# A change to a kernel

A Trainium2 kernel in raw Bass. Each change is traced through the code before it is run; then its result is given, and at the end why.

## The inputs

From the reference program:

~~~python
D_MODEL = 1024
BATCH = 1
SEQ = 256
DEPTH = 1
CTX_LEN = 256
GRID_W = 64
EPS = 1e-6
HG_HEADS = 4
HG_DK = 128
HG_DV = 128
HG_KDIM = HG_HEADS * HG_DK
HG_WIDTH = HG_HEADS * HG_DV
CHUNK = 32
HY_WIDTH = 512
HY_SHORT = 3
HY_EMB = 33
HY_FILTER_HIDDEN = 64
HY_FILTER_SCALE = 0.05
HY_DECAY_TARGET = 1e-2
HY_FAST_PCT = 0.3
HY_SLOW_PCT = 1.5
SPLIT_POINTS = (HG_KDIM, 2 * HG_KDIM, 3 * HG_KDIM, 3 * HG_KDIM + HG_WIDTH,
                3 * HG_KDIM + 2 * HG_WIDTH, 3 * HG_KDIM + 2 * HG_WIDTH + 3 * HY_WIDTH)
IN_WIDTH = 3 * HG_KDIM + 2 * HG_WIDTH + 3 * HY_WIDTH + 2 * D_MODEL
N_GROUPS = 4
EXPERTS_PER_GROUP = 8
TOP_K = 2
D_EXPERT = 512
F32 = jnp.float32
DEPTH_2 = 2
N_EVEN = (DEPTH_2 + 1) // 2
N_ODD = DEPTH_2 // 2
M_HEADS = 4
M_HEAD_DIM = D_MODEL // M_HEADS
M_WIDTH = M_HEADS * M_HEAD_DIM
M_CHUNK = 128
M_CONV = 3
P_WINDOWS = (2, 4, 8, 16)
P_GROUPS = len(P_WINDOWS)
P_GROUP_DIM = D_MODEL // P_GROUPS
P_WIDTH = P_GROUPS * P_GROUP_DIM
N_GATE = 4 * M_HEADS
def setup_inputs(seed=0):
    out = dict(first_inputs(seed))
    for name, value in second_inputs(seed + 1).items():
        if name != "x":
            out[name + "_2"] = value
    return out
def setup_inputs(seed=0):
    import zlib
    import numpy as np
    out = dict(_drawn_inputs(seed))
    spreads = {}
    factors = {'ctx': 7.865,
     'c_ctx': 8.0,
     'ada_b': 2.954,
     'norm1_g': 3.154,
     'hgrn_lb': 4.976,
     'hgrn_norm_g': 6.464,
     'hy_conv_b': 8.0,
     'hy_filt_b1': 3.851,
     'hy_filt_freq1': 5.291,
     'hy_filt_freq2': 6.272,
     'moe_router_g_b': 8.0,
     'moe_router_e_b': 4.723,
     'b_mod_2': 2.702,
     'g_pre_2': 3.625,
     'g_post_2': 6.809,
     'ab_mnorm_2': 8.0,
     'ab_pool_scale_2': 8.0,
     'c_sink_2': 64.0}
    for name, (base, spread) in spreads.items():
        noise = np.random.default_rng([zlib.crc32(name.encode()), seed]).standard_normal(out[name].shape)
        drawn = base * np.exp(spread * noise) if base else spread * noise
        out[name] = __import__('jax').numpy.asarray(drawn.astype(out[name].dtype))
    for name, factor in factors.items():
        out[name] = (out[name] * factor).astype(out[name].dtype)
    return out
~~~

## The kernel

This version passes the check below. Parts that the changes do not touch are left out, as marked.

~~~python
import functools
from contextlib import ExitStack
import numpy as np
import concourse.bass as bass
from concourse import mybir
F32 = mybir.dt.float32
I32 = mybir.dt.int32
ALU = mybir.AluOpType
ACT = mybir.ActivationFunctionType
AXX = mybir.AxisListType.X
P = 128
D = 1024
DT = D // P
T = 256
TT = T // P
# ... lines 16 to 22 left out
NX = NG * NE
# ... lines 24 to 26 left out
MH, MD = 4, 256
POOLS = (2, 4, 8, 16)
# ... lines 29 to 121 left out
    for n, at in enumerate((0, 64, 32, 96)):
# ... lines 123 to 161 left out
        self.tensor, self.words, self.at = tensor, words, 0
# ... lines 163 to 165 left out
        self.at = mark
    def take(self, *shape):
        n = int(np.prod(shape))
        n_even = n + n % 2
        assert self.at + n_even <= self.words, (self.at, n_even, self.words)
        flat = self.tensor[:, self.at:self.at + n]
        self.at += n_even
        if len(shape) == 1:
            return flat
        names = "abcdef"[:len(shape)]
        spec = f"p ({' '.join(names)}) -> p {' '.join(names)}"
        return flat.rearrange(spec, **{k: v for k, v in zip(names[1:], shape[1:])})
def bc(ap, shape):
    return ap.broadcast_to(shape)
def build(nc, d, out):
    ctx = ExitStack()
    with ctx:
        def sb(name, shape, dt=F32):
            return ctx.enter_context(nc.sbuf_tensor(name, shape, dt))
        def sem(name):
            return ctx.enter_context(nc.semaphore(name))
# ... lines 187 to 196 left out
        X = sb("X", [P, DT, T2])
        H = sb("H", [P, DT, T2])
# ... lines 199 to 207 left out
        WORK = 33300
        work = sb("work", [P, WORK])
        f_slot = [work[:, WORK - (3 + i) * SLOT // 2:WORK - (2 + i) * SLOT // 2] for i in range(4)]
        ar = Arena(work, WORK)
        bank = [ctx.enter_context(nc.psum_tensor(f"bank{i}", [P, 512], F32)) for i in range(8)]
# ... lines 213 to 279 left out
        AB_CTX = (0, 2, 4, 6, 8, 1, 3, 5, 7, 9, 10, 11, 12, 13, 14, 15, 16, 17)
# ... lines 281 to 291 left out
        F_AT = {n: 2 * i + (2 if i >= 12 else 0) for i, n in enumerate(AB_CTX)}
# ... lines 293 to 296 left out
        def chunk_wait(pe, c):
            _, s, turns, _ = chunks[c]
# ... lines 299 to 303 left out
        def load_chunk(sp, c):
            src, s, _, displaced = chunks[c]
# ... lines 306 to 785 left out
        def gla_act(act, chain):
            taken = [0]
            def tiles(n):
                for _ in range(n):
# ... lines 790 to 792 left out
                    if i < 8:
                        nc.scalar.copy(H[:, i, T:T2], b[:, 0:T]).then_inc(proj_out, 1)
                    elif i < 12:
                        if i == 8:
                            act.wait_ge(gq_done, 6)
                        nc.scalar.copy(x0_raw[:, i - 8, :], b[:, 0:T]).then_inc(proj_out, 1)
                    else:
# ... lines 800 to 803 left out
                        nc.scalar.activation(ga[:, n_ga // 8, n_ga % 8, :], b[:, 0:T], ACT.Sigmoid).then_inc(proj_out, 1)
# ... lines 805 to 823 left out
            for n in range(4):
                act.wait_ge(ctxT_mm, n + 1)
                nc.scalar.copy(ctx_rows(n // TT, n % TT), bank[n][:].rearrange("p (a t) -> p a t", a=2)).then_inc(ctxT_out, 1)
# ... lines 827 to 833 left out
            act.dma_start(X[:, :, T:T2], d["ctx_2"]).then_inc(ctx2_in, 16)
            for n in range(4):
                act.wait_ge(kdT_mm, n + 1)
                nc.scalar.copy(kd_rows[:, n // TT, n % TT, :], bank[6 + n % 2][:]).then_inc(kdT_out, 1)
# ... lines 838 to 841 left out
            for t in range(TT):
                act.wait_ge(uT_mm, t + 1)
                nc.scalar.copy(un[:, t, :], bank[U_BANKS[t]][:]).then_inc(uT_out, 1)
# ... lines 845 to 848 left out
            for m in range(4):
                act.wait_ge(u_mm, m + 1)
                nc.scalar.copy(uf[:, m, :], bank[U_BANKS[m]][:]).then_inc(u_out, 1)
# ... lines 852 to 989 left out
        def merge_act(act, chain):
# ... lines 991 to 993 left out
            for k in range(DT):
                act.wait_ge(x1_done, k + 1)
                nc.scalar.activation(H[:, k, 0:T], X[:, k, 0:T], ACT.Square).then_inc(sq_ready, 1)
            std_act(act, T)
        def merge_dve(dve, chain):
# ... lines 999 to 1012 left out
            for j in range(DT):
                dve.wait_ge(wo_mm, j + 1)
                nc.vector.scalar_tensor_tensor(out=X[:, j, 0:T], in0=bank[6 + j % 2][:, 0:T], scalar=mod1[:, 16 + j, 0:1],
                                               in1=X[:, j, 0:T], op0=ALU.mult, op1=ALU.add).then_inc(x1_done, 1)
            norm_inv_dve(dve, T)
        turns = {"pe_a": 0, "act_a": 0, "dve_a": 0, "pe_d": 0, "dve_d": 0, "raw_act": 0, "raw_dve": 0}
        wide_from = {}
        marks = {}
        A_NARROW, D_NARROW, A_WIDE, D_WIDE = (4, 5), (6, 7), (0, 1, 2, 3), (4, 5, 6, 7)
        a_mm, a_out, d_mm, d_out = sem("a_mm"), sem("a_out"), sem("d_mm"), sem("d_out")
# ... lines 1023 to 1032 left out
        def a_turn(pe):
            b, i = turn_bank("pe_a", A_NARROW, A_WIDE)
            n = free_from("pe_a", i, (A_NARROW, A_WIDE))
            if n > 0:
                pe.wait_ge(a_out, n)
            return b
# ... lines 1039 to 1044 left out
        def a_take(act):
            b, i = turn_bank("act_a", A_NARROW, A_WIDE)
            act.wait_ge(a_mm, i + 1)
            return b
        def a_seen(n=1):
            turns["dve_a"] += n
            return turns["dve_a"]
        def d_take(dve):
            b, i = turn_bank("dve_d", D_NARROW, D_WIDE)
            dve.wait_ge(d_mm, i + 1)
            return b
        def weave(a, b, na, nb):
            live = [(a, na), (b, nb)]
            while live:
                for g, n in tuple(live):
                    for _ in range(n):
                        if next(g, "end") == "end":
# ... lines 1062 to 1067 stand in the diff
            for k in range(DT):
                pe.wait_ge(sq_ready, DT * (u - (u > WEIGHTED)) + k + 1)
                for j in range(4):
                    at = s.start + j * 64
                    mm = nc.tensor.matmul(b[32 * j:32 * j + 32, 0:64], ones[:, 0:32], H[:, k, at:at + 64], start=(k == 0), stop=(k == DT - 1), skip_group_check=True)
            mm.then_inc(a_mm, 1)
# ... lines 1074 to 1081 left out
        def norm_std_turn(act):
# ... lines 1083 to 1085 left out
            nc.scalar.activation(rstd[:, u % 2, 0:64], b[:, 0:64], ACT.Sqrt, bias=epsc[:], scale=1.0 / D).then_inc(a_out, 1)
        def norm_inv_turn(dve):
            u = norm_use["dve"]
            norm_use["dve"] += 1
            dve.wait_ge(a_out, a_seen())
# ... lines 1091 to 1096 left out
        NPOOL = len(POOLS)
        ORDER = ((2, 3, 0, 1), (3, 2, 1, 0))
        Q, K, V, O, Z, PU, PG, OUT = (0, 1), (2, 3), (4, 5), (6, 7), (8, 9), (10, 11), (12, 13), (14, 15, 16, 17)
# ... lines 1100 to 1105 left out
        class Mixer:
            def __init__(self, hf, wide):
# ... lines 1108 to 1111 left out
                pairs = 2 if wide else 1
                self.qk = [ar.take(8, T) for _ in range(pairs)] * (2 // pairs)
                self.m_kv, self.m_kv_end = ar.mark() - 8 * T, ar.mark()
                self.va = [ar.take(TT, 2, MD + 1) for _ in range(pairs)] * (2 // pairs)
                m_hn = ar.mark()
                self.hn = [ar.take(TT, 2 * MD) for _ in range(pairs)] * (2 // pairs)
                self.kw = ar.take(2, TT, MD)
                self.m_kw_end = ar.mark()
                self.t1, self.t2 = ar.take(2, MD + 1), ar.take(2, MD + 1)
                self.raw = ar.take(2, 2, T + 2)
# ... lines 1122 to 1127 stand in the diff
                if not wide:
                    ar.to(m)
                self.pp = ar.take(DT, ROWP)
                self.pone, self.pcum = ar.take(2 * ROWP), ar.take(2 * ROWP)
                self.pm = ar.take(NPOOL, 2, T)
                self.yp = ar.take(DT, T)
                if wide:
                    self.pool_w, self.pool_inv = ar.take(2 * NPOOL, MD), ar.take(NPOOL, T)
                    sil = ar.take(2, 512)
                    self.yo = self.qk[0]
# ... lines 1138 to 1148 left out
            def t2_no(self, h, step, dr):
                return 16 * self.hf + 4 * h + 2 * step + dr + 1
# ... lines 1151 to 1158 left out
        def w_wait(pe, m, n):
            if m.hf == 0:
                for i in (F_AT[n], F_AT[n] + 1):
                    pe.wait_ge(f_in[i % NF], 16 * (i // NF + 1))
            else:
                chunk_wait(pe, X_AT[n])
        def w_done(m, n):
            if m.hf == 1:
                last_use[X_AT[n]] = (a_mm, turns["pe_a"])
# ... lines 1168 to 1178 left out
        def f_next(act, m, i):
            if m.hf == 0:
                for j in (i + NF, i + NF + 1):
                    if j < N_F:
                        f_load(act, j)
        def w_k(m, n, k, a, b):
            if m.hf == 0:
                return f_slot[(F_AT[n] + k // 4) % NF][:, (k % 4) * 512 + a:(k % 4) * 512 + b]
            return slot_k(X_AT[n], k, a, b)
# ... lines 1188 to 1191 left out
        def gates_pe(pe, m):
# ... lines 1193 to 1196 left out
            mm.then_inc(a_mm, 1)
        def tiles_pe(pe, m, n, split=True):
            w_wait(pe, m, n)
            for pair in range(2):
# ... lines 1201 to 1207 left out
                mm.then_inc(a_mm, 1)
# ... lines 1209 to 1211 left out
        def rows_pe(pe, m, n):
            w_wait(pe, m, n)
            for t in range(TT):
                b = a_turn(pe)
                at = m.s.start + t * P
                for k in range(DT):
                    mm = nc.tensor.matmul(b[:], H[:, k, at:at + P], w_k(m, n, k, 0, 512), start=(k == 0), stop=(k == DT - 1))
                    if k == 3:
                        yield
                mm.then_inc(a_mm, 1)
# ... lines 1222 to 1227 stand in the diff
            for q, src in enumerate((m.gt[3], m.gt[5], m.gt[6], m.gt[7])):
                for c in range(TT):
# ... lines 1230 to 1239 left out
        def mlstm_pe(pe, m, h):
            hp, hl = divmod(h, 2)
            qk, va = m.qk[hp], m.va[hp]
            b = d_turn(pe)
            for dr in range(2):
                r = 32 * dr + h
                mm = nc.tensor.matmul(b[:, dr * T:(dr + 1) * T], bc(ident[0:64, r:r + 1], [64, P]), m.negM[0:64, :], start=True, stop=True, skip_group_check=True)
            mm.then_inc(d_mm, 1)
            b = d_turn(pe)
            pe.wait_ge(raw_done, 8 * m.hf + 4 * hp + 4)
            for c in range(TT):
                s = slice(c * P, (c + 1) * P)
                for j in range(2):
                    mm = nc.tensor.matmul(b[:, s], qk[:, 4 + 2 * hl + j, s], qk[:, 2 * hl + j, s], start=(j == 0), stop=(j == 1), skip_group_check=True)
            mm.then_inc(d_mm, 1)
            b = a_turn(pe)
            for c in range(TT):
                for j in range(2):
                    mm = nc.tensor.transpose(b[:, (2 * c + j) * P:(2 * c + j + 1) * P], qk[:, 4 + 2 * hl + j, c * P:(c + 1) * P], ident[:])
            mm.then_inc(a_mm, 1)
            kw_at = turns["pe_a"]
            yield
            for step in range(2):
                for dr in range(2):
                    c = step if dr == 0 else 1 - step
                    s = slice(c * P, (c + 1) * P)
                    pe.wait_ge(s_done, 4 * m.hf + h + 1)
                    pe.wait_ge(a_out, kw_at)
                    b = d_turn(pe)
                    nc.tensor.matmul(b[:, 0:MD + 1], m.xe[:, dr, s], va[:, c, hl, :], start=True, stop=True).then_inc(d_mm, 1)
                    if m.has_cross(step):
                        pe.wait_ge(cst_done, m.cst_before(h, step, dr))
                        b = a_turn(pe)
                        for j in range(2):
                            mm = nc.tensor.matmul(b[:, 0:MD + 1], qk[:, 2 * hl + j, s], cst[:, h, dr, j, :], start=(j == 0), stop=(j == 1))
                        mm.then_inc(a_mm, 1)
                    yield
                    if m.has_update(step):
                        for j in range(2):
                            b = d_turn(pe)
                            nc.tensor.matmul(b[:, 0:MD + 1], m.kw[:, dr, c, j * P:(j + 1) * P], va[:, c, hl, :], start=True, stop=True).then_inc(d_mm, 1)
                        yield
# ... lines 1282 to 1290 left out
        def pool_pe(pe, m):
# ... lines 1292 to 1297 left out
            for g in range(NPOOL):
                pe.wait_ge(pm_done, NPOOL * m.hf + g + 1)
# ... lines 1300 to 1305 left out
        def out_pe(pe, m):
            for r in range(4):
                w_wait(pe, m, OUT[r])
# ... lines 1309 to 1320 left out
                mm.then_inc(a_mm, 1)
# ... lines 1322 to 1328 left out
        def tiles_act(act, m, n, take, split=True):
# ... lines 1330 to 1337 left out
        def raw_act(act, m, b, pair):
# ... lines 1339 to 1343 left out
            nc.scalar.copy(m.raw[:, i % 2, :, 1:T + 1], b[:].rearrange("p (j t) -> p j t", j=2)).then_inc(a_out, 1)
        def va_act(act, m, hp):
            for t in range(TT):
# ... lines 1347 to 1350 left out
                if hp == 1:
                    act.wait_ge(hn_done, m.t2_no(1, 1, 1))
                nc.scalar.copy(m.va[hp][:, t, :, 0:MD], b[:].rearrange("p (h e) -> p h e", h=2)).then_inc(a_out, 1)
                yield
        def gate_in_act(act, m):
            b = a_take(act)
            nc.scalar.activation(m.gt[0], b[:, 0:T], ACT.Identity, bias=vec("gb")).then_inc(a_out, 1)
# ... lines 1358 to 1367 left out
        def mlstm_act(act, m, h):
            act.wait_ge(xa_done, 4 * m.hf + h + 1)
            for dr in range(2):
                for c in range(TT):
                    s = slice(c * P, (c + 1) * P)
                    ins = nc.scalar.activation(m.xe[:, dr, s], m.xe[:, dr, s], ACT.Exp, bias=mcols[:, 0, m.cg(c), dr, h:h + 1])
            ins.then_inc(xe_done, 1)
            b = a_take(act)
            if h:
                act.wait_ge(cst_done, m.cst_no(h - 1, 1 if m.hf == 0 else 0, 1, 1))
            if h == 2:
                act.wait_ge(z_mul, 8 * m.hf + 4)
            for c in range(TT):
                for dr in range(2):
                    ins = nc.scalar.activation(m.kw[:, dr, c, :], b[:, c * MD:(c + 1) * MD], ACT.Copy, scale=mcols[:, 3, m.cg(c), dr, h:h + 1])
            ins.then_inc(a_out, 1)
            yield
            for step in range(2):
                for dr in range(2):
                    c = step if dr == 0 else 1 - step
                    if m.has_cross(step):
                        b = a_take(act)
                        no = m.t2_no(h, step, dr) - 2
                        if no > 16 * m.hf:
                            act.wait_ge(t2_done, no)
                        nc.scalar.activation(m.t1[:, dr, :], b[:, 0:MD + 1], ACT.Copy, scale=mcols[:, 1, m.cg(c), dr, h:h + 1]).then_inc(a_out, 1)
                    yield
                    if m.has_update(step):
                        yield
        def o_act(act, m, hp):
            for t in range(TT):
                yield
                b = a_take(act)
                if t == 1:
                    f_next(act, m, F_AT[O[hp]])
                if t == 0:
                    act.wait_ge(cst_done, m.cst_no(2 * hp + 1, 1 if m.hf == 0 else 0, 1, 1))
                else:
# ... lines 1406 to 1411 stand in the diff
                if t:
                    act.wait_ge(o_sq, 4 * m.hf + 2 * hp + 1)
                for hl in range(2):
                    ins = nc.scalar.activation(m.so[:, hl * MD:(hl + 1) * MD], m.hn[hp][:, t, hl * MD:(hl + 1) * MD], ACT.Square, accum_out=m.ss[:, 2 * t + hl:2 * t + hl + 1])
                ins.then_inc(o_sq, 1)
                if t == 1:
                    act.wait_ge(o_sq, 4 * m.hf + 2 * hp + 2)
                    nc.scalar.activation(m.ss, m.ss, ACT.Sqrt, bias=epsc[:], scale=1.0 / MD).then_inc(o_std, 1)
                yield
                b = a_take(act)
# ... lines 1422 to 1425 left out
                nc.scalar.activation(m.sz, b[:], ACT.Silu).then_inc(a_out, 1)
                yield
        def pp_act(act, m, b, g):
            act.wait_ge(pads_ready, m.hf + 2)
            nc.scalar.copy(m.pp[:, 2 * g:2 * g + 2, LP:LP + T], b[:].rearrange("p (j t) -> p j t", j=2)).then_inc(a_out, 1)
        def sil_act(act, m, b, g):
# ... lines 1432 to 1435 left out
            nc.scalar.activation(m.sil[g % 2], b[:], ACT.Silu).then_inc(a_out, 1)
# ... lines 1437 to 1440 left out
        def out_act(act, m):
            for r in range(4):
# ... lines 1443 to 1447 left out
                if r == 0 and m.hf == 0:
                    act.wait_ge(pm_done, NPOOL)
                halves = b[:].rearrange("p (j t) -> p j t", j=2)
                nc.scalar.activation(H[:, 2 * r:2 * r + 2, m.s], halves, ACT.Square).then_inc(sq_ready, 2)
                nc.scalar.copy(m.yo[:, 2 * r:2 * r + 2, :], halves).then_inc(a_out, 1)
# ... lines 1453 to 1457 left out
        def next_squares_act(act, m, ready, count):
            for k in range(DT):
                act.wait_ge(ready, count + k + 1)
                nc.scalar.activation(H[:, k, m.s], X[:, k, m.s], ACT.Square).then_inc(sq_ready, 1)
        def next_act(act, m, mod, at_shift):
            norm_std_turn(act)
            yield
            for k in range(DT):
                mod_use["act"] += 1
                act.wait_ge(scaled, mod_use["act"])
                nc.scalar.activation(H[:, k, m.s], H[:, k, m.s], ACT.Identity, bias=mod[:, at_shift + k, m.j:m.j + 1]).then_inc(hmod, 1)
            yield
        def conv_dve(dve, chain, m, c):
# ... lines 1471 to 1473 left out
            dve.wait_ge(a_out, a_seen())
# ... lines 1475 to 1527 left out
        def gate_cols_dve(dve, chain, m):
# ... lines 1529 to 1537 left out
            dve.wait_ge(d_out, turns["dve_d"])
            dve.wait_ge(mmask_in, 16)
            yield
        def mlstm_dve(dve, chain, m, h):
            L, V = chain.link, nc.vector
            hp, hl = divmod(h, 2)
            hn = m.hn[hp]
# ... lines 1545 to 1557 left out
            for step in range(2):
                for dr in range(2):
# ... lines 1560 to 1563 left out
                    if m.has_cross(step):
                        dve.wait_ge(a_out, a_seen())
# ... lines 1566 to 1576 left out
                    if step:
                        V.scalar_tensor_tensor(out=o, in0=m.t2[:, dr, 0:MD], scalar=dn, in1=o, op0=ALU.mult, op1=ALU.add).then_inc(hn_done, 1)
                    else:
                        V.tensor_scalar(o, m.t2[:, dr, 0:MD], dn, None, ALU.mult).then_inc(hn_done, 1)
# ... lines 1581 to 1595 left out
        def o_dve(dve, m, hp):
            for t in range(TT):
                yield
                dve.wait_ge(hn_done, m.t2_no(2 * hp + 1, 1, 1))
# ... lines 1600 to 1605 stand in the diff
                if t == 0:
                    at = a_seen(2)
# ... lines 1608 to 1611 left out
                for t2 in range(TT):
                    dve.wait_ge(a_out, at - 1 + t2)
                    for hl in range(2):
                        o = m.hn[hp][:, t2, hl * MD:(hl + 1) * MD]
                        nc.vector.scalar_tensor_tensor(out=o, in0=o, scalar=m.ss[:, 2 * t2 + hl:2 * t2 + hl + 1], in1=m.sz[:, hl * MD:(hl + 1) * MD],
# ... lines 1617 to 1634 left out
        def pool_mean_dve(dve, chain, m, g, no):
# ... lines 1636 to 1641 left out
            half = POOLS[g] // 2
            dve.wait_ge(a_out, no)
# ... lines 1644 to 1647 left out
            o = m.pm[:, g, :, :]
            chain.link(nc.vector.tensor_tensor(o, cu[:, :, LP + half - 1:LP + half - 1 + T], cu[:, :, LP - half - 1:LP - half - 1 + T], ALU.subtract))
            chain.link(nc.vector.tensor_tensor(o, o, bc(inv[:, g, :].unsqueeze(1), [P, 2, T]), ALU.mult))
            nc.vector.tensor_tensor(o, o, m.pp[:, 2 * g:2 * g + 2, LP:LP + T], ALU.subtract).then_inc(pm_done, 1)
        def pool_dve(dve, chain, m, c):
            for g in (2 * c, 2 * c + 1):
                pool_mean_dve(dve, chain, m, g, a_seen())
                yield
# ... lines 1656 to 1671 stand in the diff
                n = 2 * g + j
                ins = nc.vector.tensor_scalar(m.yp[:, n, :], b[:, j * T:(j + 1) * T], vec("psc", n, n + 1), None, ALU.mult)
            ins.then_inc(d_out, 1)
        def mixed_dve(dve, m):
            for g in range(NPOOL):
                mixed_group_dve(dve, m, g)
                yield
            marks["mixed", m.hf] = turns["dve_d"]
        def pg_dve(dve, m, c, split=True):
            for g in (2 * c, 2 * c + 1):
                if split:
                    yield
                dve.wait_ge(a_out, a_seen())
                dve.wait_ge(d_out, marks["mixed", m.hf])
# ... lines 1686 to 1695 left out
        def post_dve2(dve, chain, m):
# ... lines 1697 to 1702 left out
            for k in range(DT + 1):
# ... lines 1704 to 1708 left out
                if k >= 1:
                    dve.wait_ge(chain.s, scaled_to[k - 1])
                    V.tensor_tensor(X[:, k - 1, m.s], X[:, k - 1, m.s], m.yo[:, k - 1, :], ALU.add).then_inc(x_new, 1)
# ... lines 1712 to 1729 left out
        acc = ar.take(TT, D)
# ... lines 1731 to 1801 left out
        def router_act(act, chain):
# ... lines 1803 to 1807 left out
            for n in range(4):
                act.wait_ge(hrow_mm, n + 1)
                nc.scalar.copy(hrows[:, n // 2, (n % 2) * 512:(n % 2 + 1) * 512], bank[2 + n % 2][:]).then_inc(hrow_out, 1)
# ... lines 1811 to 1817 left out
        def router_dve(dve, chain):
# ... lines 1819 to 1822 left out
            ones_dve(mixers[0]).then_inc(pads_ready, 1)
# ... lines 1824 to 1857 left out
            both = slice(0, 2 * NX)
# ... lines 1859 to 1861 left out
            V.tensor_scalar(ranked[both, :], slot_no[both, 0:NX], rank[both, :], None, ALU.is_equal).then_inc(lane_out, 1)
# ... lines 1863 to 1882 left out
            V.tensor_copy(by_lane[both, :], bank[2][both, 0:T]).then_inc(lane_out, 1)
# ... lines 1884 to 1889 left out
        PASSES = [(N_WIDE + 4 * i, 4) for i in range((NX - N_WIDE) // 4)] + [(2 * i, 2) for i in range(N_WIDE // 2)]
        NPASS = len(PASSES)
        HALF = SLOT // 2
        NHALF, N_EXTRA = 9, 3
        NSTEP = 5
        gath = ar.take(DT, P)
# ... lines 1896 to 1904 stand in the diff
        half_slot = ring_half[4:6] + extra[0:1] + ring_half[0:4] + extra[1:3]
        step_in = [sem(f"step_in{i}") for i in range(NSTEP)]
        step_used = sem("step_used")
        load_at, filled_to = [], []
        for p, (_, experts) in enumerate(PASSES):
            for i in range(6):
                load_at.append(load_at[-1] + PASSES[(6 * p + i - 1) // 6][1] if load_at else 0)
                filled_to.append(16 * experts + (filled_to[-NSTEP] if len(filled_to) >= NSTEP else 0))
        gate_mm, up_mm, down_mm, silu_out, hid_out = sem("gate_mm"), sem("up_mm"), sem("down_mm"), sem("silu_out"), sem("hid_out")
# ... lines 1914 to 1920 stand in the diff
        def expert_src(w, e):
            s = w[e:e + 1] if isinstance(e, int) else w[bass.ds(e, 1), :, :]
            return s.rearrange("e p n -> p (e n)")
        def half_src(w, e, half):
            return w[bass.ds(e, 1), :, half * HALF:(half + 1) * HALF].rearrange("e p n -> p (e n)")
        def sparse_sync(sp):
            for p, (first, experts) in enumerate(PASSES):
                e = [sp.value_load(ids[0:1, first + i:first + i + 1], min_val=0, max_val=NX - 1) for i in range(experts)]
                for j, w in enumerate((wg, wu, wd)):
                    for half in range(2):
                        n = 6 * p + 2 * j + half
                        for i in range(experts):
# ... lines 1933 to 1935 left out
                            sp.dma_start(half_slot[at % NHALF], half_src(w, e[i], half)).then_inc(step_in[n % NSTEP], 16)
# ... lines 1937 to 1997 left out
        def row_ids_dve(dve, chain):
# ... lines 1999 to 2013 left out
                    L(V.tensor_tensor(spot, spot, spot_w, ALU.mult))
            L(V.tensor_scalar(row_of, row_of, -1.0, 0.0, ALU.add, ALU.max))
# ... lines 2016 to 2023 stand in the diff
                                            in_offset=bass.IndirectOffsetOnAxis(ap=row_id[:, j, t:t + 1], axis=0)).then_inc(rows_in, 16)
        def sparse_pe(pe, body):
            def gather(p):
                pe.wait_ge(pick_ready, p + 1)
                if p >= 2:
                    pe.wait_ge(py_out, 2 * p - 2)
# ... lines 2030 to 2035 left out
            def project(p, b, n, at):
                experts = PASSES[p][1]
                w = P // experts
                for half in range(2):
                    pe.wait_ge(step_in[(n + half) % NSTEP], filled_to[n + half])
# ... lines 2041 to 2048 left out
            def down(p, n):
                experts = PASSES[p][1]
                w = P // experts
                for half in range(2):
                    pe.wait_ge(step_in[(n + half) % NSTEP], filled_to[n + half])
# ... lines 2054 to 2083 left out
        def sparse_act(act, body):
            def take_gathered(p):
                act.wait_ge(gath_mm, 2 * p + 1)
                nc.scalar.copy(gath[:, 0:4, :].rearrange("p k s -> p (k s)"), bank[2][:]).then_inc(gath_out, 1)
            take_gathered(0)
            start(body)
            for p in range(NPASS):
# ... lines 2091 to 2094 left out
                nc.scalar.activation(phid, bank[0][:], ACT.Silu).then_inc(silu_out, 1)
                fill(body, p, 1)
                fill(body, p, 2)
                if p < NPASS - 1:
                    act.wait_ge(step_used, 6 * p + 4)
                    take_gathered(p + 1)
                fill(body, p, 3)
                act.wait_ge(phid_mm, p + 1)
                nc.scalar.copy(phid_t.rearrange("p f s -> p (f s)"), bank[0][:]).then_inc(phid_t_out, 1)
# ... lines 2104 to 2115 stand in the diff
            act.wait_ge(rows_in, 16 * 4)
            for t in range(TT):
                nc.scalar.activation(acc[:, t, :], acc[:, t, :], ACT.Copy, scale=row_w[:, 0, t:t + 1]).then_inc(rows_scaled, 1)
        def sparse_dve(dve, body, chain):
# ... lines 2120 to 2134 left out
            for p in range(NPASS):
# ... lines 2136 to 2139 left out
                nc.vector.tensor_tensor(phid, phid, bank[1][:], ALU.mult).then_inc(hid_out, 1)
# ... lines 2141 to 2145 left out
                if p < NPASS - 2:
# ... lines 2147 to 2149 left out
                fill(body, p, 4)
                fill(body, p, 5)
# ... lines 2152 to 2160 stand in the diff
            finish(body)
            for t in range(TT):
                dve.wait_ge(rows_scaled, t + 1)
                nc.vector.scalar_tensor_tensor(out=acc[:, t, :], in0=hrows[:, t, :], scalar=row_w[:, 1, t:t + 1], in1=acc[:, t, :], op0=ALU.mult, op1=ALU.add)
# ... lines 2165 to 2167 left out
        ar.to(m_experts)
        mixers = [Mixer(0, False)]
# ... lines 2170 to 2176 stand in the diff
            yield from tiles_pe(pe, mixers[0], Q[0])
        def head_act(act):
            gate_in_act(act, mixers[0])
            for pair in range(2):
                b = a_take(act)
                if pair == 1:
                    f_next(act, mixers[0], F_AT[Q[0]])
                raw_act(act, mixers[0], b, pair)
                yield
        def body_pe(pe):
            m = mixers[0]
            yield from tiles_pe(pe, m, K[0])
            yield from rows_pe(pe, m, V[0])
            yield from gate_cols_pe(pe, m)
            for hp in range(2):
                if hp:
# ... lines 2193 to 2201 stand in the diff
                yield from tiles_pe(pe, m, PU[c])
            yield
# ... lines 2204 to 2207 left out
        def body_act(act, chain):
            m = mixers[0]
# ... lines 2210 to 2213 left out
            for hp in range(2):
                if hp:
# ... lines 2216 to 2224 stand in the diff
                yield from pu_act(act, m, c)
            for g in range(NPOOL + 1):
# ... lines 2227 to 2230 left out
        def gates_in_dve(dve, chain, m):
            dve.wait_ge(a_out, a_seen())
            nc.vector.scalar_tensor_tensor(out=m.gt[1], in0=m.gt[0], scalar=-1.0, in1=m.gt[0], op0=ALU.mult, op1=ALU.min).then_inc(g_neg, 1)
        def body_dve(dve, chain):
# ... lines 2235 to 2253 left out
            for hp in range(2):
                if hp:
                    for c in range(4):
                        yield
                        conv_dve(dve, chain, m, 4 + c)
                        yield
# ... lines 2260 to 2268 stand in the diff
            yield from pool_late_dve(dve, chain, m)
            for c in range(2):
# ... lines 2271 to 2296 left out
        def dense_pe(pe):
# ... lines 2298 to 2306 left out
            def down(slot, buf, acc_wait):
                for n in range(4):
                    t, half = n // 2, n % 2
# ... lines 2310 to 2337 left out
        def dense_act(act):
            def expert(e, buf, first_time):
                for b in range(2):
                    act.wait_ge(gate_mm, e * 2 + (b + 1))
                    if not first_time:
# ... lines 2343 to 2349 stand in the diff
                expert(e, 0, False)
                expert(e + 1, 1, False)
        def dense_dve(dve, chain):
# ... lines 2353 to 2358 left out
            def gather(e, guard):
                for n in range(4):
                    t, half = n // 2, n % 2
# ... lines 2362 to 2369 left out
            nc.vector.memset(acc, 0.0).then_inc(acc_clear, 1)
# ... lines 2371 to 2410 left out
        def last1_act(act):
            for k in range(DT):
                act.wait_ge(accT_out, x_at[k])
                nc.scalar.activation(H[:, k, 0:T], X[:, k, 0:T], ACT.Square).then_inc(sq_ready, 1)
# ... lines 2415 to 2418 left out
            for k in range(DT):
                mod_use["act"] += 1
                act.wait_ge(scaled, mod_use["act"])
                nc.scalar.activation(H[:, k, 0:T], H[:, k, 0:T], ACT.Identity, bias=mod2[:, k, 0:1]).then_inc(hmod, 1)
        def last1_dve(dve, chain):
# ... lines 2424 to 2431 left out
            for j in range(DT):
                dve.wait_ge(accT_mm, j + 1)
                V.scalar_tensor_tensor(out=X[:, j, 0:T], in0=bank[j % 4][:, 0:T], scalar=mod1[:, 40 + j, 0:1],
                                       in1=X[:, j, 0:T], op0=ALU.mult, op1=ALU.add).then_inc(accT_out, 1)
# ... lines 2436 to 2460 left out
        yo = ar.take(DT, T)
# ... lines 2462 to 2474 left out
        def kv_ctx_pe(pe):
# ... lines 2476 to 2483 left out
            mm.then_inc(a_mm, 1)
# ... lines 2485 to 2491 left out
            mm.then_inc(a_mm, 1)
            yield
        def keys_ctx_act(act):
            b = a_take(act)
            nc.scalar.copy(ak[:, :, T:T2], b[:].rearrange("p (n t) -> p n t", n=2)).then_inc(a_out, 1)
        def values_ctx_act(act):
            b = a_take(act)
            nc.scalar.copy(av[:, 2:4, :], b[:].rearrange("p (t n) -> p t n", t=TT)).then_inc(a_out, 1)
# ... lines 2500 to 2508 stand in the diff
            last1_pe(pe)
            gates_pe(pe, m)
            queries, values, context = tiles_pe(pe, m, Q[0]), rows_pe(pe, m, V[0]), mixers[0]
# ... lines 2512 to 2614 left out
        def post_dve(dve, chain, layer, both, at_out):
# ... lines 2616 to 2623 left out
            for k in range(DT + 1):
# ... lines 2625 to 2631 left out
                if k >= 1:
                    dve.wait_ge(chain.s, scaled_to[k - 1])
                    V.tensor_tensor(X[:, k - 1, 0:n], X[:, k - 1, 0:n], yo[:, k - 1, 0:n], ALU.add).then_inc(x_new, 1)
# ... lines 2635 to 2673 left out
        def in3_act(act, chain):
# ... lines 2675 to 2678 left out
            for n in range(2):
                b = next_tile(act)
                nc.scalar.copy(ak[:, n, 0:T], b[:, 0:T]).then_inc(proj_out, 1)
            for t in range(TT):
                b = next_tile(act)
                nc.scalar.copy(av[:, t, :], b[:, 0:256]).then_inc(proj_out, 1)
# ... lines 2685 to 2714 left out
        def att_pe(pe):
            for w in range(NW + 3):
                if w < NW:
                    i, t, m, _ = duo(w)
# ... lines 2719 to 2737 left out
                if w >= 3:
                    v = w - 3
                    i, t, m, _ = duo(v)
# ... lines 2741 to 2749 left out
        def att_act(act, chain):
            for w in range(NW + 2):
# ... lines 2752 to 2760 left out
                if w >= 2:
# ... lines 2762 to 2764 left out
                    for a in range(2):
                        act.wait_ge(pT_mm, 2 * v + a + 1)
                        nc.scalar.copy(pT[:, v % 2, a, :, :].rearrange("p s t -> p (s t)"), bank[4 + a][:]).then_inc(pT_out, 1)
# ... lines 2768 to 2799 left out
        def out3_act(act, chain):
            for n in range(DT):
                b = next_tile(act)
                nc.scalar.activation(H[:, n, 0:T], b[:, 0:T], ACT.Square).then_inc(sq_ready, 1)
# ... lines 2804 to 2813 left out
        def _(act):
# ... lines 2815 to 2821 left out
        def _(dve):
# ... lines 2823 to 2828 left out
        def _(pe):
# ... lines 2830 to 2834 left out
        def _(pool):
            rows_pool(pool)
        @block.sync
        def _(sp):
# ... lines 2839 to 2862 left out
~~~

## The check

Each version is built for the chip and then run in the instruction-level simulator with its race detector on. The run must end, and the outputs must be finite and agree with the reference within bounds. A version can fail by a data race, a semaphore race, a deadlock, NaN or inf, wrong values, a read of memory that it has not written, or a refusal by the build. The simulator fills memory that was never written with NaN and refuses most reads of bytes that still belong to an earlier tile.

## Change 1, to the kernel above

~~~diff
--- before.py
+++ after.py
@@ -1062,6 +1062,9 @@
                             live.remove((g, n))
                             break
                         yield
+        def both(a, b):
+            yield from a
+            yield from b
         def norm_sum_turn(pe, s):
             u = norm_use["pe"]
             b = a_turn(pe)
@@ -1122,6 +1125,7 @@
                 end_raw = ar.mark()
                 self.negM, self.gmask = ar.take(T), self.t1[:, 0, 0:T]
                 self.ss, self.dn = ar.take(4), ar.take(2, 1)
+                self.o_rows = None if wide else ar.take(TT, 2 * MD)
                 flat = self.kw.rearrange("p d t n -> p (d t n)")
                 self.so, self.sz = flat[:, 0:512], flat[:, 512:1024]
                 top = ar.mark()
@@ -1222,6 +1226,18 @@
                 if t == 1:
                     w_done(m, n)
                 yield
+        def row_halves_pe(pe, m, n):
+            w_wait(pe, m, n)
+            for t in range(TT):
+                for half in range(2):
+                    b = a_turn(pe)
+                    at = m.s.start + t * P
+                    for k in range(DT):
+                        mm = nc.tensor.matmul(b[:, 0:MD], H[:, k, at:at + P], w_k(m, n, k, half * MD, (half + 1) * MD), start=(k == 0), stop=(k == DT - 1))
+                    mm.then_inc(a_mm, 1)
+                    if t + half == 2:
+                        w_done(m, n)
+                    yield
         def gate_cols_pe(pe, m):
             pe.wait_ge(w_exp, m.hf + 1)
             b = d_turn(pe)
@@ -1406,6 +1422,16 @@
                     act.wait_ge(o_mul, 4 * m.hf + 2 * hp + 1)
                 nc.scalar.activation(m.so, b[:], ACT.Sigmoid).then_inc(a_out, 1)
                 yield
+        def o_ahead_act(act, m, hp):
+            for t in range(TT):
+                for half in range(2):
+                    b = a_take(act)
+                    if t + half == 2:
+                        f_next(act, m, F_AT[O[hp]])
+                    if hp:
+                        act.wait_ge(o_mul, 4 * m.hf + 2 * hp)
+                    nc.scalar.activation(m.o_rows[:, t, half * MD:(half + 1) * MD], b[:, 0:MD], ACT.Sigmoid).then_inc(a_out, 1)
+                    yield
         def z_act(act, m, hp):
             for t in range(TT):
                 act.wait_ge(o_mul, 4 * m.hf + 2 * hp + 2)
@@ -1600,6 +1626,16 @@
                 dve.wait_ge(a_out, a_seen())
                 nc.vector.tensor_tensor(m.hn[hp][:, t, :], m.hn[hp][:, t, :], m.so, ALU.mult).then_inc(o_mul, 1)
                 yield
+        def o_seen_dve(m, hp):
+            for t in range(TT):
+                for half in range(2):
+                    marks["o", hp, t] = a_seen()
+                    yield
+        def o_late_dve(dve, m, hp):
+            dve.wait_ge(hn_done, m.t2_no(2 * hp + 1, 1, 1))
+            for t in range(TT):
+                dve.wait_ge(a_out, marks["o", hp, t])
+                nc.vector.tensor_tensor(m.hn[hp][:, t, :], m.hn[hp][:, t, :], m.o_rows[:, t, :], ALU.mult).then_inc(o_mul, 1)
         def z_dve(dve, chain, m, hp):
             for t in range(TT):
                 yield
@@ -1656,16 +1692,17 @@
         def pool_late_dve(dve, chain, m):
             no = turns["dve_a"]
             a_seen(NPOOL)
-            for _ in range(8):
+            for _ in range(4):
                 yield
             for g in range(NPOOL):
                 pool_mean_dve(dve, chain, m, g, no + g + 1)
-                if g:
-                    mixed_group_dve(dve, m, g - 1)
-                yield
-            mixed_group_dve(dve, m, NPOOL - 1)
-            marks["mixed", m.hf] = turns["dve_d"]
-            yield
+                yield
+            yield
+            for g in range(NPOOL):
+                mixed_group_dve(dve, m, g)
+                if g == NPOOL - 1:
+                    marks["mixed", m.hf] = turns["dve_d"]
+                yield
         def mixed_group_dve(dve, m, g):
             b = d_take(dve)
             for j in range(2):
@@ -1896,9 +1933,9 @@
         pick = ar.take(TT, P)
         spot = ar.take(TT, NX)
         spot_w = ar.take(TT, NX)
-        phid = ar.take(512)
-        phid_t = ar.take(4, P)
-        py = acc
+        py = acc[:, 0, :]
+        phid = acc[:, 1, 0:512]
+        phid_t = acc[:, 1, 512:1024].rearrange("p (f s) -> p f s", s=P)
         m_experts = ar.mark()
         extra = [work[:, WORK - n * HALF:WORK - (n - 1) * HALF] for n in (2, 1, NF + N_EXTRA)]
         ring_half = [ring[:, s, i * HALF:(i + 1) * HALF] for s in moe_slots for i in range(2)]
@@ -1914,7 +1951,7 @@
         gath_mm, phid_mm = sem("gath_mm"), sem("phid_mm")
         gath_out, phid_t_out, py_out = sem("gath_out"), sem("phid_t_out"), sem("py_out")
         pick_ready = sem("pick_ready")
-        rows_stored = [sem(f"rows_stored{i}") for i in range(2)]
+        rows_stored = sem("rows_stored")
         row_id_out, rows_in, rows_scaled = sem("row_id_out"), sem("rows_in"), sem("rows_scaled")
         expert_rows = nc.dram_tensor("expert_rows", (NPASS * P, D), F32).ap()
         token_rows = (acc, hrows)
@@ -2016,8 +2053,7 @@
             V.tensor_scalar(row_id, row_of, float(NPASS * P - 1), None, ALU.min).then_inc(row_id_out, 1)
         def rows_pool(pool):
             pool.wait_ge(row_id_out, 1)
-            for i in range(2):
-                pool.wait_ge(rows_stored[i], 16 * (NPASS // 2))
+            pool.wait_ge(rows_stored, 16 * NPASS)
             for t in range(TT):
                 for j in range(2):
                     pool.indirect_dma_start(out=token_rows[j][:, t, :], out_offset=None, in_=expert_rows,
@@ -2104,12 +2140,12 @@
                 fill(body, p, 4)
                 fill(body, p, 5)
                 act.wait_ge(step_used, 6 * p + 6)
-                if p >= 2:
-                    act.wait_ge(rows_stored[p % 2], 16 * (p // 2))
-                nc.scalar.copy(py[:, p % 2, 0:512], bank[2][:]).then_inc(py_out, 1)
+                if p:
+                    act.wait_ge(rows_stored, 16 * p)
+                nc.scalar.copy(py[:, 0:512], bank[2][:]).then_inc(py_out, 1)
                 fill(body, p, 6)
                 act.wait_ge(py_out, 2 * p + 2)
-                act.dma_start(expert_rows[p * P:(p + 1) * P, :], py[:, p % 2, :]).then_inc(rows_stored[p % 2], 16)
+                act.dma_start(expert_rows[p * P:(p + 1) * P, :], py).then_inc(rows_stored, 16)
                 for i in (7, 8):
                     fill(body, p, i)
             finish(body)
@@ -2152,9 +2188,9 @@
                 dve.wait_ge(step_used, 6 * p + 6)
                 if p == NPASS - 1:
                     nc.vector.sem_inc(moe_ring_free, 1)
-                if p >= 2:
-                    dve.wait_ge(rows_stored[p % 2], 16 * (p // 2))
-                nc.vector.tensor_copy(py[:, p % 2, 512:1024], bank[3][:]).then_inc(py_out, 1)
+                if p:
+                    dve.wait_ge(rows_stored, 16 * p)
+                nc.vector.tensor_copy(py[:, 512:1024], bank[3][:]).then_inc(py_out, 1)
                 fill(body, p, 6)
                 for i in (7, 8):
                     fill(body, p, i)
@@ -2170,7 +2206,7 @@
         assert ar.at <= WORK - (N_EXTRA + NF) * HALF, ar.at - WORK + (N_EXTRA + NF) * HALF
         ar.to(m_cst)
         mixers.append(Mixer(1, True))
-        mixers[0].yo = work[:, mixers[1].m_kw_end - DT * T:mixers[1].m_kw_end].rearrange("p (n t) -> p n t", t=T)
+        mixers[0].yo = mixers[0].pm.rearrange("p a b t -> p (a b) t")
         def head_pe(pe):
             gates_pe(pe, mixers[0])
             yield
@@ -2193,9 +2229,7 @@
                     yield from tiles_pe(pe, m, Q[1])
                     yield from tiles_pe(pe, m, K[1])
                     yield from rows_pe(pe, m, V[1])
-                yield from mlstm_pe(pe, m, 2 * hp)
-                yield from mlstm_pe(pe, m, 2 * hp + 1)
-                yield from rows_pe(pe, m, O[hp])
+                yield from weave(both(mlstm_pe(pe, m, 2 * hp), mlstm_pe(pe, m, 2 * hp + 1)), row_halves_pe(pe, m, O[hp]), 4, 1)
                 yield from rows_pe(pe, m, Z[hp])
                 yield from heads_pe(pe, m, hp)
             for c in range(2):
@@ -2216,9 +2250,7 @@
                     yield from tiles_act(act, m, Q[1], raw_act)
                     yield from tiles_act(act, m, K[1], raw_act)
                     yield from va_act(act, m, 1)
-                yield from mlstm_act(act, m, 2 * hp)
-                yield from mlstm_act(act, m, 2 * hp + 1)
-                yield from o_act(act, m, hp)
+                yield from weave(both(mlstm_act(act, m, 2 * hp), mlstm_act(act, m, 2 * hp + 1)), o_ahead_act(act, m, hp), 4, 1)
                 yield from z_act(act, m, hp)
                 yield
             for c in range(2):
@@ -2260,9 +2292,8 @@
                     a_seen(2)
                     for _ in range(4):
                         yield
-                yield from mlstm_dve(dve, chain, m, 2 * hp)
-                yield from mlstm_dve(dve, chain, m, 2 * hp + 1)
-                yield from o_dve(dve, m, hp)
+                yield from weave(both(mlstm_dve(dve, chain, m, 2 * hp), mlstm_dve(dve, chain, m, 2 * hp + 1)), o_seen_dve(m, hp), 4, 1)
+                o_late_dve(dve, m, hp)
                 yield from z_dve(dve, chain, m, hp)
                 yield from heads_dve(dve, m, hp)
             pads_dve(m).then_inc(pads_ready, 1)
@@ -2343,7 +2374,7 @@
                         act.wait_ge(hid_out, e * 2 + (b + 1 - 4))
                     nc.scalar.activation(sig[:, buf, b, :], bank[b][:], ACT.Silu).then_inc(silu_out, 1)
             for p in range(NPASS):
-                act.dma_start(expert_rows[p * P:(p + 1) * P, :], X[:, 0:2, :].rearrange("p k t -> p (k t)")).then_inc(rows_stored[p % 2], 16)
+                act.dma_start(expert_rows[p * P:(p + 1) * P, :], X[:, 0:2, :].rearrange("p k t -> p (k t)")).then_inc(rows_stored, 16)
             expert(0, 0, True)
             expert(1, 1, True)
             with act.Fori(2, NX, 2) as e:
@@ -2500,9 +2531,6 @@
         def step_on(body, n):
             for _ in range(n):
                 next(body, None)
-        def both(a, b):
-            yield from a
-            yield from b
         def mix_pe(pe):
             m = mixers[1]
             wide_from.update(pe_a=turns["pe_a"], pe_d=turns["pe_d"])
~~~

### Trace

1. Inventory in diff order.
- `both` moves up.
- `o_rows` takes 2*512 = 1024 words, narrow mixer only.
- `row_halves_pe`: four half-width `a_turn` tiles of O.
- `o_ahead_act`: sigmoid of each half into `o_rows`.
- `o_seen_dve`, `o_late_dve`: recorded `a_out` marks, then two multiplies.
- `pool_late_dve`: means earlier, mixed groups afterwards.
- `phid` and `phid_t` move into `acc`; `py` becomes `acc[:, 0, :]`.
- `rows_stored` becomes one semaphore, in the copies, the pool wait and the dense path.
- `mixers[0].yo` becomes a view of `pm`.
- The three bodies weave the mLSTM heads with O at 4:1.

2. Do the weaves issue and take a-tiles in one order? Context `mlstm_pe` yields once after the k transposes, then once per (step, dr), and again where `has_update` holds. `mlstm_act` has the same shape. The wait on `cst_no(h - 1, 1 if m.hf == 0 else 0, 1, 1)` shows updates in both steps of the context half, so 1 + 4*2 = 9 segments per head and 18 for two. O segments follow segments 4, 8, 12 and 16 on both engines. Each O segment has one `a_turn` or one `a_take`. Segment 1 (k) and the cross segments also agree. PE and ACT match. Total yields are 18 + 4, as before, because `rows_pe` and `o_act` each gave 4. The yields of `mlstm_dve` are partly left out; the printed part shows the same two loops and the same `has_cross` guard.

3. Which value does DVE wait for? `marks["o", hp, t] = a_seen()` is overwritten by half 1, so the mark is the count after the second half of row t. ACT is strict FIFO and `a_out` is incremented only by ACT in order, so half 0 is covered. `o_late_dve` first waits `hn_done` at `t2_no(2 * hp + 1, 1, 1)`, for hp=0: 4+2+1+1 = 8, the eighth normalised tile. Both `hn` heads are complete and their writes are visible to the multiply.

4. Is `o_rows` overwritten while still read? At hp=1 ACT waits `o_mul >= 2`; `o_late_dve` for hp=0 gave exactly 2. `z_act` waits `2*hp + 2`, i.e. 2 then 4. Both are reachable, and the reads precede the rewrite.

5. Removing `o_act` also removes its wait on `cst_done` before writing `m.so`, which lies in `kw`. Can `z_act` now write `so` while PE reads `kw`? The update matmuls feed d-tiles that DVE consumes within the mLSTM stream, and `o_late_dve` is issued afterwards. `z_act` starts after `o_mul`, so the path is matmul, `d_mm`, DVE, `o_mul`, ACT. The next head's write at h=2 still waits `z_mul >= 4`. That removal leaves no gap in the printed lines.

6. Bank and weight waits. `kw_at` is stored before the yield, so an inserted O tile does not raise it. The O matmul writes `b[:, 0:MD]` with start at k=0 and ACT reads exactly those 256 fp32 words, within one bank. `f_next` fires at t=1, half=1, after `a_take` of the last half, so all O reads have finished. O[0] has F slots 6, 7, loaded after K[0] (2, 3 plus NF=4), before the weave. Its own `f_next` loads 10, 11, following Z[0]'s 8, 9 triggered by V[0]. The load order stays sequential.

7. Could the pool shift deadlock against the sparse instructions? Old yields: 8+4+1 = 13. New: 4+4+1+4 = 13. PU tile g finishes at local step 2g+1 if each pair is split in two: 1, 3, 5, 7. Mean g now runs at 4+g: 4, 5, 6, 7. The last meets its tile in the same step, and DVE depends only on ACT and PE there. PE's pool work begins after 8+1 yields, and `mixed_group_dve` g=0 after 4+4+1 = 9. These agree; `pool_pe` needs `pm_done`, now given earlier.

8. `py` single-buffered. Pass 0 has no wait; pass 1 waits `rows_stored >= 16`; the last waits 16*(NPASS-1). ACT issues the store of pass p after `py_out >= 2p+2`, and the next ACT and DVE copies wait for its full count. Only one sparse store is outstanding, so the Trainium skill's DMA page warning about two in-flight DMAs filling one count does not apply. The dense path issues NPASS stores without intermediate waits, but the pool waits for the total, 16*NPASS, which only all of them can supply.

9. `phid` and `phid_t` occupy `acc[:, 1, 0:512]` and `[512:1024]`, disjoint from `py = acc[:, 0, :]`. The indirect DMA into `acc` follows the last store, which follows `step_used >= 6p+6`, thus the last PE read of `phid_t`. Shapes [P,512] and [P,4,128] are the old ones. Whether router scratch uses `acc` in pass 0 is not printed; acc was already reserved for `py`.

10. Space: two removed takes free 512+512 = 1024 words, and `o_rows` adds 1024. The narrow mixer starts 1024 lower; `top` includes `o_rows`, so its end is unchanged where `top` rules.

11. `mixers[0].yo` over `pm`: 4*2*256 = 2048 words, viewed as [P,8,256], right for `yo`. Are means still read when `out_act` writes? It takes an out tile through `a_mm`, and matmuls complete in program order, so PE's pool reads are over; `pm_done >= NPOOL` covers DVE. `yp`, read by `out_pe`, is a separate take.

12. Does mixer 1 overwrite this `yo` before mixer 0's post step? Mixer 1 starts at `m_cst`, whose distance from `m_experts` is left out, as are the head sizes of both mixers. The old yo lay in mixer 1's `hn`/`kw`; the new one lies directly below `yp`, and shifts down with the base. No overlap with an early `raw` or `qk` write can be derived from printed lines.

13. Does the late O multiply form a cycle? In one segment DVE waits only for earlier ACT and its own work, while ACT's `z_act` waits for DVE. ACT's store of pass p comes after fill 6, but DVE's py copy of p needs only the store of p-1. No cycle forms.

14. Weighing: counts, marks and reuse waits close. The riskiest new access is ACT writing `yo` over `pm`, closed by `act.wait_ge(pm_done, NPOOL)` and the out tile's `a_mm`. The remaining risk is the unprinted address overlap with mixer 1, which could appear as a race or as wrong values. The forecast is a pass.

Verdict before the run: it passes the check (chance of passing: 75 in 100).

### Result

The version passed the check. It also gave the right result on a Trainium2 chip.

## Why change 1 passed

A near version failed with a data race:

~~~text
RaceCondition: Single-core race (core 0)
WRITE(work) without proper synchronization with prior op READ(work) which is PE instruction #3327, but this WRITE is only synchronized with PE instructions through #3318.
Prior Instruction I-9071 :  PE Matmult wait:S[yp_done]>=4 out=[dt.float32@bank4_set:[[512, 128], [1, 256]]] in=[dt.float32@work_set+15298:[[33300, 128], [1, 256]], dt.float32@work_set+25108:[[33300, 128], [1, 128]]] start_tensor_calc=True stop_tensor_calc=False tile_size=(128, 128) tile_position=(0, 0) 
Current Instruction I-761 : ACT TensorCopy out=[dt.float32@work_set+14884:[[33300, 128], [1, 512]]] in=[dt.float32@bank5_set:[[512, 128], [1, 512]]]  update:S[a_out]++1
~~~

From that version to this one:

~~~diff
--- before.py
+++ after.py
@@ -2207,5 +2207,5 @@
         ar.to(m_cst)
         mixers.append(Mixer(1, True))
-        mixers[0].yo = work[:, mixers[1].m_kw_end - DT * T:mixers[1].m_kw_end].rearrange("p (n t) -> p n t", t=T)
+        mixers[0].yo = mixers[0].pm.rearrange("p a b t -> p (a b) t")
         def head_pe(pe):
             gates_pe(pe, mixers[0])
~~~

The place where this could most easily have broken is the output step of the first mixer. ACT copies each finished tile into `m.yo` while PE still reads `yp` for the next tile. `pe_a` alternates banks 4 and 5, so nothing orders that copy after the later reads. Safety therefore has to come from addresses.

The line that provides it is `mixers[0].yo = mixers[0].pm.rearrange("p a b t -> p (a b) t")`. `pm` and `yp` are separate takes of 2048 words each, and `pm` is dead by then. `act.wait_ge(pm_done, NPOOL)` covers DVE's pool means. The out tile's `a_mm` covers PE's earlier reads of `pm`, since matmuls complete in program order, as the Trainium skill's TensorE page states.

The near version anchored `yo` at `mixers[1].m_kw_end - DT * T`. Its ACT copy from bank 5 writes words 14884 to 15395. A matmul into bank 4, waiting on `yp_done`, reads words 15298 to 15553, so 98 words overlap. The message names only addresses, but the one line that differs moves only `yo` and the race went with it, so the copy is the one into `yo`; the matmul's wait on `yp_done` points to `yp` as its operand.

Before the change, the first mixer likely sat 1024 words higher, because `phid` and `phid_t` were taken below it. That would have kept the words then being read in `yp` clear of the old `yo`; the addresses of that version are not printed. The allocator rule comes from the code and the race from the message.

The trace in hindsight. The forecast was right. Step 11 decided it: it gives both orderings for `pm` and notes that `yp`, read by `out_pe`, "is a separate take". Step 10 had the 1024-word drop of the narrow mixer, but no step tied it to the old `yo` address, which is why that line had to change.

Step 12 rested on left-out head sizes and the distance from `m_cst`. The pass settles its doubt about mixer 1 overwriting `yo` for the checked program. Steps 2, 9 and 10 also leaned on unprinted parts: the `mlstm_dve` yields, router scratch and `top`. The run found no fault in any of them, and the chip result was right too.

To carry over. When removed takes shift an arena, recheck every view anchored to another object's mark against the shifted buffers still being read. Do so especially where an output copy overlaps the next tile's matmuls.
